# A change to a kernel

A Trainium2 kernel in raw Bass. Each change is traced through the code before it is run; then its result is given, and at the end why.

## The inputs

From the reference program:

~~~python
D_MODEL = 1024
BATCH = 1
SEQ = 512
DEPTH = 1
DEC_BATCH = 8
DEC_SEQ = 4
PAST_LEN = 4096
PAGE_SIZE = 128
S5_WIDTH = D_MODEL // 2
S5_GROUP = 16
S5_GROUPS = S5_WIDTH // S5_GROUP
S5_STATE = 64
MLA_HEADS = 8
QK_NOPE = 64
QK_ROPE = 32
V_DIM = 64
Q_LORA = 384
KV_LORA = 256
ROPE_BASE = 10000.0
Q_BLOCK = 128
D_FF = 2816
NORM_EPS = 1e-6
IN_WIDTH = S5_WIDTH + Q_LORA + KV_LORA + QK_ROPE + 2 * D_MODEL
SPLITS = (S5_WIDTH, S5_WIDTH + Q_LORA, S5_WIDTH + Q_LORA + KV_LORA,
          S5_WIDTH + Q_LORA + KV_LORA + QK_ROPE, S5_WIDTH + Q_LORA + KV_LORA + QK_ROPE + D_MODEL)
kernel_name = "hybrid_s5_mla_macaron_step"
~~~

The reference program's inputs, by name, type and shape:

~~~text
x_prompt: float32 [1, 512, 1024]
x_sample: float32 [8, 4, 1024]
cache_latent: float32 [1, 320, 128, 256]
cache_k_rope: float32 [1, 320, 128, 32]
state_ssm_re: float32 [1, 8, 32, 64]
state_ssm_im: float32 [1, 8, 32, 64]
page_table: int32 [8, 32]
g_ffn1: float32 [1, 1024]
w_ffn1_gate: float32 [1, 1024, 2816]
w_ffn1_up: float32 [1, 1024, 2816]
w_ffn1_down: float32 [1, 2816, 1024]
g_mix: float32 [1, 1024]
w_in: float32 [1, 1024, 3232]
s5_a_re: float32 [1, 32, 64]
s5_a_im: float32 [1, 32, 64]
s5_log_dt: float32 [1, 32]
s5_b_re: float32 [1, 32, 64, 16]
s5_b_im: float32 [1, 32, 64, 16]
s5_c_re: float32 [1, 32, 16, 64]
s5_c_im: float32 [1, 32, 16, 64]
s5_d: float32 [1, 32, 16]
w_glu: float32 [1, 512, 512]
b_glu: float32 [1, 512]
w_a_out: float32 [1, 512, 1024]
g_q: float32 [1, 384]
w_uq: float32 [1, 384, 8, 96]
g_kv: float32 [1, 256]
w_uk: float32 [1, 256, 8, 64]
w_uv: float32 [1, 256, 8, 64]
w_b_out: float32 [1, 512, 1024]
w_out: float32 [1, 1024, 1024]
g_ffn2: float32 [1, 1024]
w_ffn2_gate: float32 [1, 1024, 2816]
w_ffn2_up: float32 [1, 1024, 2816]
w_ffn2_down: float32 [1, 2816, 1024]
g_final: float32 [1024]
~~~

## The kernel

This version passes the check below. Parts that the changes do not touch are left out, as marked.

~~~python
import math
import numpy as np
import concourse.bass as bass
from concourse import mybir
FP = mybir.dt.float32
FR = mybir.dt.float32r
U32 = mybir.dt.uint32
I32 = mybir.dt.int32
ALU = mybir.AluOpType
ACT = mybir.ActivationFunctionType
AX = mybir.AxisListType
P = 128
D_MODEL, SEQ, DEC_BATCH, DEC_SEQ = 1024, 512, 8, 4
NEW = DEC_BATCH * DEC_SEQ
TOK = SEQ + NEW
HALF = TOK // 2
KC = D_MODEL // P
# ... lines 18 to 20 left out
UC = S5_WIDTH // P
ST = S5_GROUPS * S5_STATE // P
SEG = 128
NSEG = SEQ // SEG
H, NOPE, ROPE, VD = 8, 64, 32, 64
Q_LORA, KV_LORA = 384, 256
QC, LC = Q_LORA // P, KV_LORA // P
PAGE, N_PAGES = 128, 32
HT = H * DEC_SEQ
GRP = 4
UNIT = 8
UJ = UNIT // GRP
NKV = 3
UPB = N_PAGES // UNIT
SCALE = float(np.float32((NOPE + ROPE) ** -0.5))
EPS = 1e-6
MASKED = -1e30
WCH = 12
NRAW = 4
# ... lines 40 to 43 left out
def build(nc, a):
# ... lines 45 to 53 left out
        cursor[0] = off + -(-size // 32) * 32
        at(name, shape, dt, off)
        return mem[name]
    def region(size):
        off = cursor[0]
        cursor[0] += size
# ... lines 60 to 65 stand in the diff
    raw = new("raw", [NRAW, WCH, P])
    w_hi = new("w_hi", [2, WCH, P], FR)
    w_lo = new("w_lo", [2, WCH, P], FR)
    ident = new("ident", [P])
    ones = new("ones", [P])
    causal = new("causal", [P])
# ... lines 72 to 74 left out
    gains = new("gains", [4 * KC + LC + QC + 2 * UC])
    G_FFN1, G_MIX, G_FFN2, G_FIN = 0, KC, 2 * KC, 3 * KC
    G_KV = 4 * KC
    G_Q = G_KV + LC
# ... lines 79 to 85 left out
    stat = new("stat", [5, DEC_BATCH * (UPB + 1)])
# ... lines 87 to 98 left out
    x_hi = at("x_hi", [KC, TOK], FR, rx)
# ... lines 100 to 111 left out
    RX, RH, RT, RF = 2 * KC * T4, 2 * max(BLOCKS) * T4, 8 * T4, 229344 - rf
    q = inside("q", [H, TOK], FP, rx, 0, RX)
    u = inside("u", [UC, TOK], FP, rh, 0, RH)
    ckv = inside("ckv", [LC, TOK], FP, rh, 4 * T4, RH)
# ... lines 116 to 119 left out
    w_ukt = inside("w_ukt", [H, KV_LORA], FP, rh, 16 * T4, RH)
# ... lines 121 to 131 left out
    qlat = inside("qlat", [LC, DEC_BATCH, HT], FP, rf, 4096, RF)
    bw = inside("bw", [2, UC, P], FP, rf, 0, RF)
    RING = (NRAW + 4) * WCH * P * 4
# ... lines 135 to 149 left out
    v_new = inside("v_new", [KV_LORA], FP, ring_at, small_at + 4096, RING)
    pt_new = inside("pt_new", [DEC_BATCH * HT], FP, ring_at, small_at + 5120, RING)
    qrep = inside("qrep", [DEC_BATCH, HT], FP, ring_at, small_at + 6144, RING)
    newmask = inside("newmask", [DEC_BATCH * NEW], FP, ring_at, small_at + 7168, RING)
    s_new = inside("s_new", [DEC_BATCH * NEW], FP, ring_at, small_at + 8192, RING)
    p_new = inside("p_new", [DEC_BATCH * NEW], FP, ring_at, small_at + 9216, RING)
# ... lines 156 to 160 left out
    o_n = inside("o_n", [DEC_BATCH, KV_LORA], FP, rh, 7 * T4 + 11264, RH)
# ... lines 162 to 184 left out
    x_s = d[:, 0, :, :]
# ... lines 186 to 195 left out
    S_MIX = 2 * D_FF // P + 2 * KC
# ... lines 197 to 203 left out
    T_Q = S_MIX + 10
# ... lines 205 to 226 left out
    N_FFN1, N_MIX, N_KV, N_Q, N_FFN2, N_FIN = range(6)
    SQ0 = [0, 8, 16, 18, 21, 29]
# ... lines 229 to 233 left out
                return 8 if r < GU[0] or GU[0] + KC <= r < GU[0] + KC + GU[1] else BLOCKS[r >= GU[0] + KC]
        return 6 if S_Q <= s < S_GLU else 8
    def column(v):
        return (UPB + 1) * (v // UPB) + v % UPB + 1
    def halves(ap):
        return ap.rearrange("p (b n) -> p b n", b=2)
# ... lines 240 to 256 stand in the diff
    block.__enter__()
    @block.sync
    def _(sp):
        def load(dst, src, s):
            sp.dma_start(dst, src).then_inc(s, 16)
        def slot(s, pos, src, n, free=True):
            if free:
                sp.wait_ge(S.lo_done, s - NRAW + 1)
            sp.dma_start(raw[:, pos, 0:n, :], src.rearrange("p (c n) -> p c n", n=P)).then_inc(sem["raw_in%d" % pos], 16)
        def slots(s0, src, count, n, first=0):
            assert s0 % NRAW == 0
            whole = count // NRAW
            if whole:
                with sp.Fori(0, whole) as i:
                    for r in range(NRAW):
# ... lines 272 to 281 stand in the diff
        load(s5p[:, 0:3, :], a["s5par"], S.s5_in)
        load(cre[:, :, :], a["cre"], S.s5_in)
        load(cim[:, :, :], a["cim"], S.s5_in)
        load(pt_sb[0:1, :], a["pt_row"], S.pt_in)
        load(gidx[:, :], a["pt_lane"], S.pt_in)
        def ffn_slots(s0, gu, da, db, skip):
# ... lines 288 to 295 left out
        sp.wait_ge(S.tile_done, S_MIX)
# ... lines 297 to 303 left out
        def unit(v, ready=()):
# ... lines 305 to 307 left out
            if v >= NKV:
                sp.wait_ge(S.un_pv, v - NKV + 1)
            for g, page in enumerate(pages):
                load(kv[v % NKV][:, g, :], a["kv_src"][bass.ds(page, 1)].rearrange("a p n -> p (a n)"), sem["unit_in%d" % (v % NKV)])
        sp.wait_ge(S.idx_done, 1)
        sp.wait_ge(S.tile_done, T_Q)
        load(bw[:, :, :, :], a["b_w"], S.b_in)
        unit(0)
        sp.wait_ge(S.tile_done, T_GLU)
# ... lines 317 to 319 left out
        sp.wait_ge(S.q_done, H)
        for v in range(2, DEC_BATCH * UPB):
            unit(v)
            if v == 3:
                sp.wait_ge(S.kvn_done, LC)
                load(a["ckv_out"], ckv[:, :, :], S.kept)
                load(a["krope_out"], krope[0:ROPE, :], S.kept)
        sp.wait_ge(S.nh_done, 1)
        load(a["ssm_s"], n_last[:, :, :, :], S.nls)
        sp.wait_ge(S.h_done, ST)
        sp.wait_ge(S.un_pv, DEC_BATCH * UPB)
        for s in range(S_GLU, S_FFN2):
            slot(s, s % NRAW, a["w_post"][s - S_GLU], 8)
            if s == S_A:
# ... lines 334 to 341 stand in the diff
    def _(act):
        own = [0]
        def link(ins):
            own[0] += 1
            ins.then_inc(S.act_own, 1)
            act.wait_ge(S.act_own, own[0])
        def split_hi(s, tiles, i=0, n=None):
            if s >= S_END:
                return
            n = slot_chunks(s) if n is None else n
            act.wait_ge(sem["raw_in%d" % (s % NRAW)], 16 * (s // NRAW + 1) + 16 * i)
            if tiles is not None:
                act.wait_ge(S.tile_done, tiles)
            nc.scalar.copy(w_hi[:, s % 2, 0:n, :], raw[:, s % NRAW, 0:n, :]).then_inc(S.hi_done, 1)
        def split_next(s):
            split_hi(s, last_tile(s - 2) + 1)
        def square(norm, k, src):
            if k >= 2:
                act.wait_ge(S.sum_done, SUM0[norm] + max(1, k - 2))
            nc.scalar.activation(m_sq[:, k % 2, :], src, ACT.Square).then_inc(S.sq_done, 1)
        def scaled_hi(dst, src, g):
            nc.scalar.activation(dst, src, ACT.Copy, scale=gains[:, g:g + 1]).then_inc(S.xhi_done, 1)
        def root(norm, bank, width):
            act.wait_ge(S.ss_done, norm + 1)
            nc.scalar.activation(halves(rms[:, :]), e[:, bank:bank + 2, 0:HALF], ACT.Sqrt,
                                 bias=lane[:, 1:2], scale=1.0 / width).then_inc(S.rms_done, 1)
        def ffn(s0, t0, f0, norm, g_next, norm_next):
            s, t, f = s0, t0, f0
            for b, nb in enumerate(BLOCKS):
                def gate_up(i, last=False):
                    for r in range(4):
                        n = nb if last and r >= 2 else 8
                        split_hi(s + r + 2, t + r + 1 + 4 * i, i, n)
                        if b == 0 and r == 0 and isinstance(i, int) and i == 0:
                            root(norm, 0, D_MODEL)
                        j = r // 2
                        if r % 2 == 0:
                            act.wait_ge(S.evac, t + r + 1 + 4 * i)
                            nc.scalar.activation(silu[:, j, :], gate[:, j, :], ACT.Silu).then_inc(S.silu_done, 1)
                        else:
                            act.wait_ge(S.hid_done, f + j + 1 + 2 * i)
                            nc.scalar.copy(hid_hi[:, 2 * i + j, :], hid[:, j, :]).then_inc(S.hidh_done, 1)
                gate_up(0)
                if nb // 2 > 2:
                    with act.Fori(1, nb // 2 - 1) as i:
                        gate_up(i)
                gate_up(nb // 2 - 1, last=True)
                s, t, f = s + 2 * nb, t + 2 * nb, f + nb
                if s0 == 0 and b == 0:
                    s5_parameters()
                for m in range(KC):
                    split_hi(s + m + 2, t + m + 1)
                    if b == 1:
                        act.wait_ge(S.evac, t + m + 1)
# ... lines 396 to 401 stand in the diff
            nc.scalar.activation(s5p[:, DT, :], s5p[:, LDT, :], ACT.Exp).then_inc(S.s5_act, 1)
            act.wait_ge(S.s5_dve, 1)
            nc.scalar.activation(s5p[:, MAG, :], s5p[:, TA, :], ACT.Exp).then_inc(S.s5_act, 1)
            act.wait_ge(S.s5_dve, 2)
# ... lines 406 to 419 stand in the diff
            split_hi(t + i + 2, t + i + 1)
            if i == 0:
                root(N_MIX, 0, D_MODEL)
            if i == 3:
                act.wait_ge(S.evac, t + 3)
                for k in range(LC):
                    square(N_KV, k, ckv[:, k, :])
            if i == 5:
                root(N_KV, 2, KV_LORA)
            if i == 7:
                act.wait_ge(S.evac, t + 6)
                act.wait_ge(S.sum_done, SUM0[N_KV] + 1)
                for k in range(QC):
                    square(N_Q, k, cq[:, k, :])
                    nc.scalar.activation(cq_hi[:, k, :], cq[:, k, :], ACT.Copy,
                                         scale=gains[:, G_Q + k:G_Q + k + 1]).then_inc(S.cqh_done, 1)
# ... lines 436 to 439 left out
        act.wait_ge(S.new_nm, 1)
        nc.scalar.activation(p_new[0:HT, :], s_new[0:HT, :], ACT.Exp).then_inc(S.new_exp, 1)
        def unit_exp(v):
            c = column(v)
            act.wait_ge(S.un_nm, v + 1)
# ... lines 445 to 536 left out
    def _(pool):
        own = [0]
        def link(ins):
            own[0] += 1
            ins.then_inc(S.pool_own, 1)
            pool.wait_ge(S.pool_own, own[0])
# ... lines 543 to 549 left out
        def ffn(t0, f0, norm_next):
            t, f = t0, f0
            for b, nb in enumerate(BLOCKS):
                with pool.Fori(0, nb // 2) as i:
                    for j in range(2):
                        pool.wait_ge(S.silu_done, f + j + 1 + 2 * i)
                        pool.wait_ge(S.evac, t + 2 * j + 2 + 4 * i)
                        nc.gpsimd.tensor_tensor(hid[:, j, :], silu[:, j, :], up[:, j, :], ALU.mult).then_inc(S.hid_done, 1)
                        pool.wait_ge(S.hidh_done, f + j + 1 + 2 * i)
                        nc.gpsimd.tensor_tensor(hid_lo[:, 2 * i + j, :], hid[:, j, :],
                                                hid_hi[:, 2 * i + j, :].bitcast(FP), ALU.subtract).then_inc(S.hidl_done, 1)
                t, f = t + 2 * nb + KC, f + nb
                if t0 == 0 and b == 0:
                    phase_table()
                if b == 1:
                    add_squares(norm_next, KC)
# ... lines 566 to 607 left out
        for hd in range(H):
# ... lines 609 to 612 left out
        def sum_in(j):
            pool.wait_ge(S.fwd_done, j + 1)
            nc.gpsimd.tensor_tensor(s_fwd[:, 0, :], s_fwd[:, 0, :], s_fwd[:, 1, :], ALU.add)
            nc.gpsimd.tensor_tensor(s_fwd[:, 2, :], s_fwd[:, 2, :], s_fwd[:, 3, :], ALU.subtract).then_inc(S.in_done, 1)
# ... lines 617 to 623 left out
        def gather(v):
            if v >= DEC_BATCH * UPB:
                return
            if v >= NKR:
                pool.wait_ge(S.un_pe, v - NKR + 1)
            for j in range(UJ):
                n = v * UJ + j
                nc.gpsimd.indirect_dma_start(kr[v % NKR][:, j, :], None, a["kr_src"],
                                             bass.IndirectOffsetOnAxis(ap=gidx32[:, n:n + 1].bitcast(U32), axis=0)
                                             ).then_inc(sem["rope_in%d" % (v % NKR)], 16)
        def sample_step(t):
# ... lines 635 to 646 left out
            nc.gpsimd.tensor_tensor(n_tmp[:, 1], old[1], ai, ALU.mult)
            nc.gpsimd.tensor_tensor(n_tmp[:, 2], old[1], ar, ALU.mult)
            link(nc.gpsimd.tensor_tensor(n_tmp[:, 3], old[0], ai, ALU.mult))
            nc.gpsimd.tensor_tensor(n_tmp[:, 0], n_tmp[:, 0], n_tmp[:, 1], ALU.subtract)
            link(nc.gpsimd.tensor_tensor(n_tmp[:, 2], n_tmp[:, 2], n_tmp[:, 3], ALU.add))
            nc.gpsimd.tensor_tensor(now[0], n_tmp[:, 0], xin[0], ALU.add)
# ... lines 653 to 663 stand in the diff
        for j in range(ST):
            if j == 3:
                pool.wait_ge(S.nx_done, 4)
            if j + 1 < ST:
                sum_in(j + 1)
            sum_out(j)
# ... lines 670 to 673 left out
            if j == 3 * DEC_SEQ:
                nc.gpsimd.tensor_copy(n_last[:, 0], n_h[:, :, 0, DEC_SEQ - 1::DEC_SEQ])
                nc.gpsimd.tensor_copy(n_last[:, 1], n_h[:, :, 1, DEC_SEQ - 1::DEC_SEQ]).then_inc(S.nh_done, 1)
        pool.wait_ge(S.h_done, ST)
        for x, (k, hh) in zip((NTURN, TH, SHALF, DEN), ((KRE, 22), (KIM, 23), (KRE, 23), (KIM, 22))):
            ins = nc.gpsimd.tensor_tensor(s5p[:, x, :], s5p[:, k, :], s5p[:, hh, :], ALU.mult)
        link(ins)
        nc.gpsimd.tensor_tensor(s5p[:, 22, :], s5p[:, NTURN, :], s5p[:, TH, :], ALU.subtract)
        nc.gpsimd.tensor_tensor(s5p[:, 23, :], s5p[:, SHALF, :], s5p[:, DEN, :], ALU.add).then_inc(S.h_last, 1)
        pool.wait_ge(S.ny_pe, 1)
        pool.wait_ge(S.h_last, 1)
        for x in range(2):
            ins = nc.gpsimd.tensor_copy(k_h[NOPE:NOPE + ROPE, x, :], krope[NOPE:NOPE + ROPE, 0:SEQ])
        ins.then_inc(S.krope_cp, 1)
        pool.wait_ge(S.krope_cp, 1)
        for m in range(KC):
            pool.wait_ge(S.evac, T_B + 4 * (m // 2) + 2 + m % 2 + 1)
            if m >= 2:
                pool.wait_ge(S.m_ready, m - 1)
# ... lines 693 to 698 stand in the diff
        def link(ins):
            own[0] += 1
            ins.then_inc(S.dve_own, 1)
            dve.wait_ge(S.dve_own, own[0])
        def split_lo(s, i=0, n=None):
            if s >= S_END:
                return
            n = slot_chunks(s) if n is None else n
            dve.wait_ge(S.hi_done, s + 1 + 4 * i)
            nc.vector.tensor_tensor(w_lo[:, s % 2, 0:n, :], raw[:, s % NRAW, 0:n, :],
                                    w_hi[:, s % 2, 0:n, :].bitcast(FP), ALU.subtract).then_inc(S.lo_done, 1)
# ... lines 710 to 713 left out
        def inverse(norm, dst, link_it=True):
            dve.wait_ge(S.rms_done, norm + 1)
# ... lines 716 to 718 left out
        def scale_out(t, dst, by, lo=0, hi=P):
            dve.wait_ge(S.tile_done, t + 1)
            nc.vector.tensor_tensor(halves(dst), d[lo:hi, t % 2, :, 0:HALF], halves(by[lo:hi, :]), ALU.mult).then_inc(S.evac, 1)
        def ffn(s0, t0, f0, norm, g_next, x_count):
            s, t = s0, t0
            for b, nb in enumerate(BLOCKS):
                def gate_up(i, last=False):
                    for r in range(4):
                        split_lo(s + r + 2, i, nb if last and r >= 2 else 8)
                        if b == 0 and r == 0 and isinstance(i, int) and i == 0:
                            inverse(norm, rstd)
                        dst = (gate, up)[r % 2][:, r // 2, :]
                        dve.wait_ge(S.tile_done, t + r + 1 + 4 * i)
                        nc.vector.tensor_tensor(halves(dst), d[:, r % 2, :, 0:HALF], halves(rstd[:, :]), ALU.mult).then_inc(S.evac, 1)
                if s0 == 0 and b == 1:
                    dve.wait_ge(S.table_done, 1)
                gate_up(0)
                if nb // 2 > 2:
                    with dve.Fori(1, nb // 2 - 1) as i:
                        gate_up(i)
                gate_up(nb // 2 - 1, last=True)
                s, t = s + 2 * nb, t + 2 * nb
                if s0 == 0 and b == 0:
                    s5_parameters()
                for m in range(KC):
                    split_lo(s + m + 2)
                    dve.wait_ge(S.tile_done, t + m + 1)
                    nc.vector.scalar_tensor_tensor(out=halves(h[:, m, :]), in0=dtile(t + m), scalar=0.5, in1=halves(h[:, m, :]),
                                                   op0=ALU.mult, op1=ALU.add).then_inc(S.evac, 1)
                    if b == 1 and g_next is not None:
                        scaled_lo(x_lo[:, m, :], h[:, m, :], g_next + m, x_hi[:, m, :], S.xhi_done, x_count + m + 1, S.x_ready)
                s, t = s + KC, t + KC
        def s5_parameters():
# ... lines 752 to 761 left out
            nc.vector.tensor_scalar(gidx32[:, :], gidx[:, :], float(ROPE), lane[:, 0:1], ALU.mult, ALU.add).then_inc(S.idx_done, 1)
# ... lines 763 to 767 left out
            nc.vector.engine_nop().then_inc(S.s5_dve, 1)
            dve.wait_ge(S.s5_act, 3)
            tt(COST, SHALF, SHALF, ALU.mult)
            link(nc.vector.tensor_scalar(p(COST), p(COST), -2.0, 1.0, ALU.mult, ALU.add))
            nc.vector.engine_nop().then_inc(S.s5_dve, 1)
# ... lines 773 to 777 left out
            link(nc.vector.reciprocal(p(DEN), p(DEN)))
            link(nc.vector.tensor_scalar(p(NR), p(ABR), -1.0, None, ALU.add))
            tt(TA, NR, ARE, ALU.mult)
            tt(TB, ABI, AIM, ALU.mult)
            tt(TA, TA, TB, ALU.add)
            tt(KRE, TA, DEN, ALU.mult)
            tt(TA, ABI, ARE, ALU.mult)
            tt(TB, NR, AIM, ALU.mult)
# ... lines 786 to 798 stand in the diff
        for i in range(10):
            split_lo(t + i + 2)
            if i == 0:
                inverse(N_MIX, rstd)
            scale_out(t + i, dests[i][:, :], rstd)
            if i == 5:
                dve.wait_ge(S.krot_done, 1)
                nc.vector.tensor_copy(halves(krope[:, :]), e[:, 0:2, 0:HALF]).then_inc(S.krope_done, 1)
            if i == 6:
                inverse(N_KV, rkv)
                for c in range(LC):
                    nc.vector.scalar_tensor_tensor(out=ckv[:, c, :], in0=ckv[:, c, :], scalar=gains[:, G_KV + c:G_KV + c + 1],
                                                   in1=rkv[:, :], op0=ALU.mult, op1=ALU.mult).then_inc(S.kvn_done, 1)
# ... lines 812 to 817 left out
        for hd in range(H):
            t = T_Q + hd
            if hd % 2 == 0:
                dve.wait_ge(S.tile_done, t + 1)
            dve.wait_ge(S.tile_done, t + 1)
            if hd >= 2:
                dve.wait_ge(S.q_done, hd - 1)
            nc.vector.tensor_tensor(halves(q[0:NOPE, hd, :]), d[0:NOPE, t % 2, :, 0:HALF], halves(rq[0:NOPE, :]), ALU.mult)
            nc.vector.tensor_tensor(halves(qparts[NOPE:NOPE + ROPE, hd % 2, 0, :]), d[NOPE:NOPE + ROPE, t % 2, :, 0:HALF],
                                    halves(trigq[NOPE:NOPE + ROPE, :]), ALU.mult)
            nc.vector.tensor_tensor(halves(qparts[NOPE:NOPE + ROPE, hd % 2, 1, :]), d[NOPE + ROPE:P, t % 2, :, 0:HALF],
# ... lines 829 to 857 stand in the diff
            c = tcos[:, j:j + 1, :].to_broadcast([P, NSEG, SEG])
            s = tsin[:, j:j + 1, :].to_broadcast([P, NSEG, SEG])
            return c, s
        def forward(j):
            dve.wait_ge(S.x_pe, 2 * j + 2)
            c, s = phases(j)
            xr, xi = seg(x_s[:, 0, :]), seg(x_s[:, 1, :])
            nc.vector.tensor_tensor(seg(s_fwd[:, 0, :]), xr, c, ALU.mult)
# ... lines 866 to 871 stand in the diff
                if j >= 1:
                    dve.wait_ge(S.bwd_done, j)
            mag = s5p[:, MAG, j:j + 1].to_broadcast([P, SEG])
            for g in segments:
                lo, hi = g * SEG, (g + 1) * SEG
                for x in range(2):
                    ins = nc.vector.tensor_tensor_scan(s_rot[:, x, lo:hi], mag, s_fwd[:, 2 * x, lo:hi],
                                                       0.0 if g == 0 else carry[:, 2 + x:3 + x], ALU.mult, ALU.add)
                if g == NSEG - 1:
                    ins.then_inc(S.rot_done, 1)
                    dve.wait_ge(S.rot_done, j + 1)
# ... lines 883 to 888 left out
        def backward(j):
            if j >= 1:
                dve.wait_ge(S.h_done, j)
# ... lines 892 to 896 left out
            nc.vector.tensor_tensor(seg(s_bwd[:, 3, :]), si, c, ALU.mult).then_inc(S.bwd_done, 1)
        def add_skip(c):
            dve.wait_ge(S.y_pe, 4 * c + 4)
            nc.vector.scalar_tensor_tensor(out=y[:, c, 0:SEQ], in0=u[:, c, 0:SEQ], scalar=gains[:, DSKIP + c:DSKIP + c + 1],
                                           in1=y_s, op0=ALU.mult, op1=ALU.add).then_inc(S.skip_done, 1)
        def unit_max(v):
            c = column(v)
            one, before = slice(c, c + 1), slice(c - 1, c)
            dve.wait_ge(S.un_pe, v + 1)
            link(nc.vector.tensor_reduce(stat[:, 2, one], e[:, v % 2, 0:UJ * PAGE], AX.X, ALU.max, negate=True))
            link(nc.vector.tensor_tensor(stat[:, 0, one], stat[:, 2, one], stat[:, 0, before], ALU.min))
            nc.vector.tensor_tensor(stat[:, 2, one], stat[:, 0, one], stat[:, 0, before], ALU.subtract).then_inc(S.un_nm, 1)
        def unit_add(v):
            c, b = column(v), v // UPB
            one, before = slice(c, c + 1), slice(c - 1, c)
            dve.wait_ge(S.un_pv, v + 1)
            nc.vector.scalar_tensor_tensor(out=stat[:, 4, one], in0=stat[:, 4, before], scalar=stat[:, 3, one],
                                           in1=stat[:, 1, one], op0=ALU.mult, op1=ALU.add)
            nc.vector.scalar_tensor_tensor(out=o_n[:, b, :], in0=o_n[:, b, :], scalar=stat[:, 3, one],
                                           in1=e[:, 3, 0:KV_LORA], op0=ALU.mult, op1=ALU.add).then_inc(S.un_o, 1)
        def aside(v):
            if v < 4:
                dve.wait_ge(S.nx_pe, v + 1)
                nc.vector.tensor_copy(n_x[:, v::4, :, :], new_p.rearrange("p (c x n) -> p c x n", c=UC, x=2)).then_inc(S.nx_done, 1)
            elif v % UPB == 1 and v // UPB + 1 < DEC_BATCH:
# ... lines 922 to 928 stand in the diff
            if v % 2 == 0:
                scan(j, range(NSEG // 2))
            elif j + 1 < ST:
                forward(j + 1)
            if v + 1 < DEC_BATCH * UPB:
                unit_max(v + 1)
# ... lines 935 to 943 left out
        nc.vector.tensor_scalar(s5p[:, NR, 0:8], stat[:, 0, last], -1.0, None, ALU.mult).then_inc(S.c_max, 1)
        add_skip(UC - 1)
        dve.wait_ge(S.ny_pe, 1)
        for c in range(UC):
            ins = nc.vector.scalar_tensor_tensor(out=y[:, c, SEQ:TOK], in0=u[:, c, SEQ:TOK], scalar=gains[:, DSKIP + c:DSKIP + c + 1],
                                                 in1=y_n[:, c * NEW:(c + 1) * NEW], op0=ALU.mult, op1=ALU.add)
        ins.then_inc(S.ny_done, 1)
# ... lines 951 to 1010 left out
        def attended(hd):
            dve.wait_ge(S.o_pe, 4 * hd + 4)
            lo = VD * (hd % 2)
# ... lines 1014 to 1051 left out
        def merged_lo(m):
            dve.wait_ge(S.mh_done, m + 1)
            nc.vector.scalar_tensor_tensor(out=m_lo[:, m, :], in0=merged[:, m % 2, :], scalar=0.5, in1=m_hi[:, m, :].bitcast(FP),
                                           op0=ALU.mult, op1=ALU.subtract).then_inc(S.m_ready, 1)
# ... lines 1056 to 1067 left out
        merged_lo(KC - 2)
        merged_lo(KC - 1)
        for m in range(KC):
            t = T_OUT + m
            split_lo(S_OUT + m + 2)
            dve.wait_ge(S.tile_done, t + 1)
            nc.vector.tensor_tensor(halves(h[:, m, :]), dtile(t), halves(h[:, m, :]), ALU.add).then_inc(S.evac, 1)
# ... lines 1075 to 1083 stand in the diff
        def products(par, pos, c0, nk, xh, xl, m=P, wait_x=None, value=0, columns=(0, 1)):
            for k in range(nk):
                if wait_x is not None:
                    pe.wait_ge(wait_x, value + k + 1)
                for w, x in ((w_hi, xh), (w_hi, xl), (w_lo, xh)):
                    for b in columns:
                        first = k == 0 and x is xh and w is w_hi
# ... lines 1091 to 1093 left out
        def tile(s, t, pos, c0, nk, xh, xl, i_s=0, i_t=0, free=True, **kw):
            pe.wait_ge(S.lo_done, s + 1 + i_s)
            if free:
                pe.wait_ge(S.evac, t - 1 + i_t)
            products(t % 2, pos, c0, nk, xh, xl, **kw).then_inc(S.tile_done, 1)
        def column_sums(norm, bank, before=None):
            if before is not None:
                pe.wait_ge(*before)
            pe.wait_ge(S.sum_done, SUM0[norm + 1] if norm < N_FIN else SUM0[N_FIN] + KC - 1)
            for b in range(2):
                ins = mm(e[:, bank + b, 0:HALF], ones[:, :], m_sum[:, b * HALF:(b + 1) * HALF], start=True, stop=True)
            ins.then_inc(S.ss_done, 1)
        def ffn(s0, t0, f0, norm, x_count, before):
            s, t, f = s0, t0, f0
            for b, nb in enumerate(BLOCKS):
                wx = dict(wait_x=S.x_ready, value=x_count) if b == 0 else {}
                tile(s, t, 0, 0, KC, x_hi, x_lo, free=t > 0, **wx)
                if b == 0:
                    column_sums(norm, 0, before)
                tile(s + 1, t + 1, 1, 0, KC, x_hi, x_lo)
                with pe.Fori(1, nb) as i:
                    for r in range(2):
                        tile(s + r, t + r, r, 0, KC, x_hi, x_lo, i_s=2 * i, i_t=2 * i)
                s, t, f = s + 2 * nb, t + 2 * nb, f + nb
                tile(s, t, 0, 0, nb, hid_hi, hid_lo, wait_x=S.hidl_done, value=f - nb)
                tile(s + 1, t + 1, 1, 0, nb, hid_hi, hid_lo)
                with pe.Fori(1, KC // 2) as i:
# ... lines 1121 to 1128 stand in the diff
            tile(t + i, t + i, i % 2, 0, KC, x_hi, x_lo, **wx)
            if i == 0:
                column_sums(N_MIX, 0, (S.rms_done, N_FFN1 + 1))
            if i == 4:
                pe.wait_ge(S.ktrig_done, 1)
                pe.wait_ge(S.rms_done, N_MIX + 1)
                for b in range(2):
                    ins = mm(e[:, b, 0:HALF], ropesum[0:2 * ROPE, :], ktrig[0:2 * ROPE, b * HALF:(b + 1) * HALF], start=True, stop=True)
                ins.then_inc(S.krot_done, 1)
# ... lines 1138 to 1173 stand in the diff
                pe.wait_ge(S.skip_done, j // 4)
            pe.wait_ge(S.h_done, j + 1)
            mm(y_s[lo:lo + 32, :], kc[:, 0, j, :], s_h[:, j % 2, 0, :], start=True, stop=False)
            mm(y_s[lo:lo + 32, :], kc[:, 1, j, :], s_h[:, j % 2, 1, :], start=False, stop=True).then_inc(S.y_pe, 1)
        def unit_scores(v):
            b, x = v // UPB, v % 2
            pe.wait_ge(sem["unit_in%d" % (v % NKV)], 16 * UNIT * (v // NKV + 1))
            pe.wait_ge(sem["rope_in%d" % (v % NKR)], 16 * UJ * (v // NKR + 1))
            if v >= 2:
                pe.wait_ge(S.un_exp, v - 1)
            for c in range(LC):
                for g in range(GRP):
                    mm(e[32 * g:32 * g + 32, x, 0:UJ * PAGE], qlat[:, c, b, :], kv[v % NKV][:, g::GRP, c * PAGE:(c + 1) * PAGE],
                       start=c == 0, stop=False)
            for g in range(GRP):
                ins = mm(e[32 * g:32 * g + 32, x, 0:UJ * PAGE], qrep[32 * g:32 * g + 32, b, :], kr[v % NKR][32 * g:32 * g + 32, :, :],
                         start=False, stop=True)
            ins.then_inc(S.un_pe, 1)
        def unit_turn(v):
            pe.wait_ge(S.un_exp, v + 1)
            if v >= 1:
                pe.wait_ge(S.un_pt, v)
            for j in range(UJ):
                ins = mm(e[:, 2, j * P:(j + 1) * P], p_n[:, v % 2, j * P:(j + 1) * P], ident[:, :], start=True, stop=True)
            ins.then_inc(S.un_t, 1)
        def unit_values(v):
            pe.wait_ge(S.un_pt, v + 1)
            if v >= 1:
                pe.wait_ge(S.un_o, v)
# ... lines 1203 to 1206 left out
            ins.then_inc(S.un_pv, 1)
        def aside(v):
            if v < 4:
                if v:
                    pe.wait_ge(S.nx_done, v)
                rows = slice(32 * v, 32 * v + 32)
                for c in range(UC):
                    for x in range(2):
                        o = (2 * c + x) * NEW
                        ins = mm(new_p[:, o:o + NEW], bw[rows, x, c, :], u[rows, c, SEQ:TOK], start=True, stop=True)
                ins.then_inc(S.nx_pe, 1)
            elif v % UPB == 1 and v // UPB + 1 < DEC_BATCH:
                b = v // UPB + 1
                pe.wait_ge(S.nx_done, 4)
                pe.wait_ge(S.new_done, b)
# ... lines 1222 to 1235 stand in the diff
            ins = new_values(b, e[0:HT, 1, b * KV_LORA:(b + 1) * KV_LORA])
        ins.then_inc(S.new_pv, 1)
        pe.wait_ge(S.new_done, 2)
        for v in range(DEC_BATCH * UPB):
            j = v // 2
            unit_turn(v)
# ... lines 1242 to 1244 left out
            if v:
                pe.wait_ge(S.un_pt, v)
# ... lines 1247 to 1253 left out
            if v:
                pe.wait_ge(S.un_o, v)
            keep_warm(e[:, 3, :], 256)
            unit_values(v)
        pe.wait_ge(S.nh_done, 1)
        pe.wait_ge(S.new_done, DEC_BATCH)
        for j in range(ST):
            lo = 32 * (j % 4)
# ... lines 1262 to 1293 left out
        for hd in range(H):
            lo = VD * (hd % 2)
# ... lines 1296 to 1322 left out
        def values(n):
            hd, i = n // 4, n % 4
            lo = VD * (hd % 2)
# ... lines 1326 to 1458 left out
def kernel(**inputs):
# ... lines 1460 to 1469 left out
    y, ckv, kr = tokens(r["y_out"]), tokens(r["ckv_out"]), r["krope_out"].T
    split = lambda v: (v[:SEQ].reshape(1, SEQ, -1), v[SEQ:].reshape(DEC_BATCH, DEC_SEQ, -1))
# ... lines 1472 to 1477 left out
~~~

## The check

Each version is built for the chip and then run in the instruction-level simulator with its race detector on. The run must end, and the outputs must be finite and agree with the reference within bounds. A version can fail by a data race, a semaphore race, a deadlock, NaN or inf, wrong values, a read of memory that it has not written, or a refusal by the build. The simulator fills memory that was never written with NaN and refuses most reads of bytes that still belong to an earlier tile. The race detector takes semaphore waits and drains, with what follows from them, as order. Queue order serves between TensorE's matmuls and transposes, except in the row-tile case below; on another engine it does not order a compute instruction's write after an earlier compute instruction's read, whatever the distance. It also counts as data races, when nothing orders them, two engines on one PSUM bank and 32-partition quadrant, reads included; two matmuls from different row tiles of one tiling mode into one bank and quadrant; and two Pool instructions in which different Q7 cores both read or both write the same 16 partitions, the cores being counted from each operand's start partition. A wait on an engine's compute instruction covers its earlier compute instructions. Most reads of SBUF or PSUM bytes last written under another tensor's name are refused, padding included.

## Change 1, to the kernel above

~~~diff
--- before.py
+++ after.py
@@ -60,6 +60,7 @@
         return off
     T4 = TOK * 4
     POOL = a["kv_src"].shape[0]
+    DVE_Y = 5
     h = new("h", [KC, TOK])
     rstd = new("rstd", [TOK])
     ring_at = cursor[0]
@@ -240,17 +241,17 @@
     def dtile(t):
         return d[:, t % 2, :, 0:HALF]
     sem_names = (["raw_in%d" % i for i in range(NRAW)] + ["unit_in%d" % i for i in range(NKV)] + ["rope_in%d" % i for i in range(len(kr))] +
-                 """x_in consts_in s5_in pt_in mixw_in braw_in h0_in mask_in stores
-                 hi_done lo_done tile_done evac sq_done sum_done ss_done rms_done rstd_done xhi_done x_ready
-                 silu_done hid_done hidh_done hidl_done s5_act s5_dve s5_pool table_done idx_done
-                 ktrig_done krot_done krope_done kvn_done cqh_done cq_ready trigq_done q_done
-                 qlat_pe qlat_done kept new_s new_nm new_exp new_t new_pt new_pv new_done skip_done b_in nx_pe nx_done nh_own nh_done
-                 x_pe fwd_done in_done scan_own rot_done bwd_done h_done y_pe h_last
+                 """x_in0 x_in1 x_in2 x_in3 gains_in consts_in s5_in pt_in mixw_in h0_in mask_in stores
+                 hi_done lo_done tile_done evac sq_done sum_done ss_done rms_done xhi_done x_ready
+                 silu_done hid_done hidh_done hidl_done s5_act s5_dve table_done idx_done
+                 ktrig_done krot_done krope_done kvn_done cqh_done cq_ready q_done
+                 qlat_pe qlat_done kept new_s new_nm new_exp new_t new_pt new_pv new_done skip_done b_in nx_pe nx_done nh_done
+                 x_pe fwd_done in_done rot_done bwd_done h_done y_pe h_last
                  krope_cp s_pe nm_done exp_done diag_done dve_own t_pe pt_done o_pe o_done
-                 un_pe un_sn un_nm un_exp un_t un_pt un_pv un_o vnew_pe vnew_done
+                 un_pe un_nm un_exp un_t un_pt un_pv un_o  vnew_done
                  c_t c_max c_b c_f c_lt c_w c_o c_olat c_u c_ot
                  oh_done o_ready gelu_done zh_done z_ready glu_act zg_done gh_done g_ready
-                 gate_done prods merged_done mh_done m_ready y_out nls c_olat_sb c_uv ny_pe ny_done act_own pool_own""".split())
+                 gate_done merged_done mh_done m_ready rstd_fin gain_done y_dve y_pool o_clear nls c_olat_sb c_uv ny_pe ny_done act_own pool_own""".split())
     sem = {n: nc.alloc_semaphore(n) for n in sem_names}
     S = type("Sems", (), sem)
     block = nc.Block()
@@ -272,10 +273,10 @@
                         slot(s0 + r + NRAW * i, r, src[first + r + NRAW * i], n)
             for r in range(whole * NRAW, count):
                 slot(s0 + r, r % NRAW, src[first + r], n)
-        load(h[:, :, :], a["x"], S.x_in)
-        load(gains[:, :], a["gains"], S.consts_in)
-        for r in range(NRAW):
-            slot(r, r, a["w_gu1"][r], 8, free=False)
+        load(gains[:, :], a["gains"], S.gains_in)
+        for i in range(4):
+            load(h[:, 2 * i:2 * i + 2, :], a["x"][:, 2 * i:2 * i + 2, :], sem["x_in%d" % i])
+            slot(i, i, a["w_gu1"][i], 8, free=False)
         for dst, src in ((ones, "ones"), (ident, "ident"), (causal, "causal"), (ropesum, "ropesum"),
                          (groupsum, "groupsum"), (trig, "trig"), (lane, "lane")):
             load(dst[:, :], a[src], S.consts_in)
@@ -334,8 +335,11 @@
                 sp.wait_ge(S.h_last, 1)
                 load(a["ssm_p"], s5p[:, 22:24, :], S.stores)
         ffn_slots(S_FFN2, "w_gu2", "w_d2a", "w_d2b", 0)
-        for m in range(KC):
-            sp.wait_ge(S.y_out, m + 1)
+        for m in (0, 1, DVE_Y, 2, 3, DVE_Y + 1, 4, DVE_Y + 2):
+            if m < DVE_Y:
+                sp.wait_ge(S.y_dve, m + 1)
+            else:
+                sp.wait_ge(S.y_pool, m - DVE_Y + 1)
             load(a["y_out"][:, m, :], h[:, m, :], S.stores)
         sp.wait_ge(S.stores, 16 * (1 + KC))
     @block.scalar
@@ -396,6 +400,10 @@
                         square(norm_next, m, h[:, m, :])
                         if g_next is not None:
                             scaled_hi(x_hi[:, m, :], h[:, m, :], g_next + m)
+                        else:
+                            act.wait_ge(S.sq_done, SQ0[N_FIN] + m + 1)
+                            nc.scalar.activation(h[:, m, :], h[:, m, :], ACT.Copy,
+                                                 scale=gains[:, G_FIN + m:G_FIN + m + 1]).then_inc(S.gain_done, 1)
                 s, t = s + KC, t + KC
         def s5_parameters():
             act.wait_ge(S.s5_in, 48)
@@ -406,14 +414,15 @@
             nc.scalar.activation(s5p[:, SINT, :], s5p[:, TH, :], ACT.Sin)
             nc.scalar.activation(s5p[:, SHALF, :], s5p[:, TH, :], ACT.Sin, scale=0.5).then_inc(S.s5_act, 1)
             nc.scalar.mul(cim[:, :, :], cim[:, :, :], -1.0).then_inc(S.s5_act, 1)
-        act.wait_ge(S.x_in, 16)
-        act.wait_ge(S.consts_in, 128)
-        split_hi(0, None)
+        act.wait_ge(S.gains_in, 16)
         for k in range(KC):
+            if k % 2 == 0:
+                act.wait_ge(sem["x_in%d" % (k // 2)], 16)
+            scaled_hi(x_hi[:, k, :], h[:, k, :], G_FFN1 + k)
+            if k < 2:
+                split_hi(k, None)
             square(N_FFN1, k, h[:, k, :])
-            scaled_hi(x_hi[:, k, :], h[:, k, :], G_FFN1 + k)
-            if k == 0:
-                split_hi(1, None)
+        act.wait_ge(S.consts_in, 112)
         ffn(0, 0, 0, N_FFN1, G_MIX, N_MIX)
         t = S_MIX
         for i in range(10):
@@ -653,11 +662,12 @@
             link(nc.gpsimd.tensor_tensor(now[1], n_tmp[:, 2], xin[1], ALU.add))
         pool.wait_ge(S.idx_done, 1)
         pool.wait_ge(S.tile_done, T_GLU)
+        nc.gpsimd.memset(o_n[:, :, :], 0.0).then_inc(S.o_clear, 1)
+        sum_in(0)
         gather(0)
         gather(1)
-        sum_in(0)
         gather(2)
-        pool.wait_ge(S.new_t, 1)
+        pool.wait_ge(S.new_pt, 1)
         for v in range(OWN_KR, NKR):
             gather(v)
         pool.wait_ge(S.h0_in, 16)
@@ -693,6 +703,10 @@
             nc.gpsimd.tensor_tensor(merged[:, m % 2, :], a_branch[:, m, :], b_branch[:, m % 2, :], ALU.add).then_inc(S.merged_done, 1)
         add_squares(N_FFN2, KC)
         ffn(T_FFN2, D_FF // P, N_FIN)
+        pool.wait_ge(S.gain_done, KC)
+        pool.wait_ge(S.rstd_fin, 1)
+        for m in range(DVE_Y, KC):
+            nc.gpsimd.tensor_tensor(h[:, m, :], h[:, m, :], rstd[:, :], ALU.mult).then_inc(S.y_pool, 1)
     @block.vector
     def _(dve):
         own = [0]
@@ -786,13 +800,14 @@
             tt(TA, TA, TB, ALU.subtract)
             tt(KIM, TA, DEN, ALU.mult)
             nc.vector.engine_nop().then_inc(S.s5_dve, 1)
-        dve.wait_ge(S.x_in, 16)
-        dve.wait_ge(S.consts_in, 128)
-        split_lo(0)
+        dve.wait_ge(S.gains_in, 16)
         for k in range(KC):
+            if k % 2 == 0:
+                dve.wait_ge(sem["x_in%d" % (k // 2)], 16)
             scaled_lo(x_lo[:, k, :], h[:, k, :], G_FFN1 + k, x_hi[:, k, :], S.xhi_done, k + 1, S.x_ready)
-            if k == 0:
-                split_lo(1)
+            if k < 2:
+                split_lo(k)
+        dve.wait_ge(S.consts_in, 112)
         ffn(0, 0, 0, N_FFN1, G_MIX, KC)
         t = S_MIX
         dests = [kraw, ckv[:, 0, :], ckv[:, 1, :], cq[:, 0, :], cq[:, 1, :], cq[:, 2, :]] + [u[:, c, :] for c in range(UC)]
@@ -829,29 +844,6 @@
                                     halves(trigq[NOPE + ROPE:P, :]), ALU.mult).then_inc(S.evac, 1)
             if hd % 2 == 1 and hd // 2 + 2 < H // 2:
                 split_lo(S_Q + hd // 2 + 2)
-        dve.wait_ge(S.qlat_pe, 1)
-        for c in range(LC):
-            nc.vector.tensor_copy(qlat[:, c].rearrange("p b (h t) -> p h b t", h=H),
-                                  e[:, 0, c * 256:(c + 1) * 256].rearrange("p (h b t) -> p h b t", h=H, b=DEC_BATCH))
-        nc.vector.tensor_copy(qrep[:, :, :], e[:, 1, 0:256].rearrange("p (b n) -> p b n", b=DEC_BATCH)).then_inc(S.qlat_done, 1)
-        nc.vector.memset(stat[:, 0, 0::UPB + 1], -MASKED)
-        nc.vector.memset(stat[:, 4, 0::UPB + 1], 0.0)
-        nc.vector.memset(o_n[:, :, :], 0.0)
-        dve.wait_ge(S.mask_in, 16)
-        dve.wait_ge(S.new_s, 1)
-        by_batch = s_new[0:HT, :].rearrange("p (b n) -> p b n", b=DEC_BATCH)
-        link(nc.vector.tensor_tensor(s_new[0:HT, :], e[0:HT, 0, 0:DEC_BATCH * NEW], newmask[0:HT, :], ALU.add))
-        link(nc.vector.tensor_reduce(stat[0:HT, 0, 0::UPB + 1], by_batch, AX.X, ALU.max, negate=True))
-        nm = stat[0:HT, 0, 0::UPB + 1].rearrange("p (b o) -> p b o", o=1).to_broadcast([HT, DEC_BATCH, NEW])
-        nc.vector.tensor_tensor(by_batch, by_batch, nm, ALU.add).then_inc(S.new_nm, 1)
-        dve.wait_ge(S.vnew_pe, 1)
-        nc.vector.tensor_copy(v_new[0:NEW, :], e[0:NEW, 3, 0:KV_LORA]).then_inc(S.vnew_done, 1)
-        dve.wait_ge(S.new_exp, 1)
-        nc.vector.tensor_reduce(stat[0:HT, 4, 0::UPB + 1], p_new[0:HT, :].rearrange("p (b n) -> p b n", b=DEC_BATCH), AX.X, ALU.add)
-        dve.wait_ge(S.new_t, 1)
-        nc.vector.tensor_copy(pt_new[0:NEW, :], e[0:NEW, 2, 0:DEC_BATCH * HT]).then_inc(S.new_pt, 1)
-        dve.wait_ge(S.new_pv, 1)
-        nc.vector.tensor_copy(o_n[0:HT, 0:2, :].rearrange("p b n -> p (b n)"), e[0:HT, 1, :]).then_inc(S.new_done, 2)
         def seg(ap):
             return ap.rearrange("p (s n) -> p s n", s=NSEG)
         def phases(j):
@@ -866,6 +858,29 @@
             nc.vector.tensor_tensor(seg(s_fwd[:, 1, :]), xi, s, ALU.mult)
             nc.vector.tensor_tensor(seg(s_fwd[:, 2, :]), xi, c, ALU.mult)
             nc.vector.tensor_tensor(seg(s_fwd[:, 3, :]), xr, s, ALU.mult).then_inc(S.fwd_done, 1)
+        forward(0)
+        dve.wait_ge(S.qlat_pe, 1)
+        for c in range(LC):
+            nc.vector.tensor_copy(qlat[:, c].rearrange("p b (h t) -> p h b t", h=H),
+                                  e[:, 0, c * 256:(c + 1) * 256].rearrange("p (h b t) -> p h b t", h=H, b=DEC_BATCH))
+        nc.vector.tensor_copy(qrep[:, :, :], e[:, 1, 0:256].rearrange("p (b n) -> p b n", b=DEC_BATCH)).then_inc(S.qlat_done, 1)
+        nc.vector.memset(stat[:, 0, 0::UPB + 1], -MASKED)
+        nc.vector.memset(stat[:, 4, 0::UPB + 1], 0.0)
+        dve.wait_ge(S.mask_in, 16)
+        dve.wait_ge(S.new_s, 1)
+        by_batch = s_new[0:HT, :].rearrange("p (b n) -> p b n", b=DEC_BATCH)
+        link(nc.vector.tensor_tensor(s_new[0:HT, :], e[0:HT, 3, 0:DEC_BATCH * NEW], newmask[0:HT, :], ALU.add))
+        link(nc.vector.tensor_reduce(stat[0:HT, 0, 0::UPB + 1], by_batch, AX.X, ALU.max, negate=True))
+        nm = stat[0:HT, 0, 0::UPB + 1].rearrange("p (b o) -> p b o", o=1).to_broadcast([HT, DEC_BATCH, NEW])
+        nc.vector.tensor_tensor(by_batch, by_batch, nm, ALU.add).then_inc(S.new_nm, 1)
+        nc.vector.tensor_copy(v_new[0:NEW, :], e[0:NEW, 3, 256:256 + KV_LORA]).then_inc(S.vnew_done, 1)
+        dve.wait_ge(S.new_exp, 1)
+        nc.vector.tensor_reduce(stat[0:HT, 4, 0::UPB + 1], p_new[0:HT, :].rearrange("p (b n) -> p b n", b=DEC_BATCH), AX.X, ALU.add)
+        dve.wait_ge(S.new_t, 1)
+        nc.vector.tensor_copy(pt_new[0:NEW, :], e[0:NEW, 2, 0:DEC_BATCH * HT]).then_inc(S.new_pt, 1)
+        dve.wait_ge(S.o_clear, 1)
+        dve.wait_ge(S.new_pv, 1)
+        nc.vector.tensor_copy(o_n[0:HT, 0:2, :].rearrange("p b n -> p (b n)"), e[0:HT, 1, :]).then_inc(S.new_done, 2)
         def scan(j, segments):
             if segments[0] == 0:
                 dve.wait_ge(S.in_done, j + 1)
@@ -922,7 +937,6 @@
                 b = v // UPB + 1
                 dve.wait_ge(S.new_pv, b)
                 nc.vector.tensor_copy(o_n[0:HT, b, :], new_p[0:HT, :]).then_inc(S.new_done, 1)
-        forward(0)
         unit_max(0)
         for v in range(DEC_BATCH * UPB):
             j = v // 2
@@ -1075,9 +1089,10 @@
             scaled_lo(x_lo[:, m, :], h[:, m, :], G_FFN2 + m, x_hi[:, m, :], S.xhi_done, 3 * KC + m + 1, S.x_ready)
         ffn(S_FFN2, T_FFN2, D_FF // P, N_FFN2, None, 0)
         inverse(N_FIN, rstd)
-        for m in range(KC):
-            nc.vector.scalar_tensor_tensor(out=h[:, m, :], in0=h[:, m, :], scalar=gains[:, G_FIN + m:G_FIN + m + 1],
-                                           in1=rstd[:, :], op0=ALU.mult, op1=ALU.mult).then_inc(S.y_out, 1)
+        nc.vector.engine_nop().then_inc(S.rstd_fin, 1)
+        dve.wait_ge(S.gain_done, KC)
+        for m in range(DVE_Y):
+            nc.vector.tensor_tensor(h[:, m, :], h[:, m, :], rstd[:, :], ALU.mult).then_inc(S.y_dve, 1)
     @block.tensor
     def _(pe):
         mm = nc.tensor.matmul
@@ -1121,8 +1136,7 @@
                     for r in range(2):
                         tile(s + r, t + r, r, 0, nb, hid_hi, hid_lo, i_s=2 * i, i_t=2 * i)
                 s, t = s + KC, t + KC
-        pe.wait_ge(S.consts_in, 128)
-        ffn(0, 0, 0, N_FFN1, 0, None)
+        ffn(0, 0, 0, N_FFN1, 0, (S.consts_in, 112))
         t = S_MIX
         for i in range(10):
             wx = dict(wait_x=S.x_ready, value=KC) if i == 0 else {}
@@ -1138,36 +1152,43 @@
                 column_sums(N_KV, 2)
             if i == 8:
                 column_sums(N_Q, 2, (S.rms_done, N_KV + 1))
+        def state_inputs(j, x):
+            if j >= 1:
+                pe.wait_ge(S.fwd_done, j)
+            lo, c = 32 * (j % 4), j // 4
+            mm(x_s[:, x, :], bw[lo:lo + 32, x, c, :], u[lo:lo + 32, c, 0:SEQ], start=True, stop=True).then_inc(S.x_pe, 1)
+        def latent_queries(hd):
+            pe.wait_ge(S.evac, T_Q + hd + 1)
+            for c in range(LC):
+                mm(e[:, 0, c * 256 + hd * NEW:c * 256 + (hd + 1) * NEW], w_ukt[0:NOPE, hd, c * P:(c + 1) * P],
+                   q[0:NOPE, hd, SEQ:TOK], start=True, stop=True)
+        pe.wait_ge(S.mixw_in, 48)
         for hd in range(H):
             wx = dict(wait_x=S.cq_ready, value=0) if hd == 0 else {}
             tile(S_Q + hd // 2, T_Q + hd, (S_Q + hd // 2) % 2, 3 * (hd % 2), QC, cq_hi, cq_lo, **wx)
-        pe.wait_ge(S.mixw_in, 48)
-        pe.wait_ge(S.evac, T_Q + H)
-        pe.wait_ge(S.krope_done, 1)
-        for c in range(LC):
-            for hd in range(H):
-                mm(e[:, 0, c * 256 + hd * NEW:c * 256 + (hd + 1) * NEW], w_ukt[0:NOPE, hd, c * P:(c + 1) * P],
-                   q[0:NOPE, hd, SEQ:TOK], start=True, stop=True)
+            if hd == 0:
+                pe.wait_ge(S.krope_done, 1)
+            if hd >= 2:
+                latent_queries(hd - 2)
+        latent_queries(H - 2)
+        latent_queries(H - 1)
+        pe.wait_ge(S.b_in, 16)
+        state_inputs(0, 0)
+        state_inputs(0, 1)
         pe.wait_ge(S.q_done, H)
         mm(e[:, 1, 0:256], ropesum[NOPE:NOPE + ROPE, :],
            q[NOPE:NOPE + ROPE, :, SEQ:TOK].rearrange("p h (b t) -> p b h t", b=DEC_BATCH), start=True, stop=True).then_inc(S.qlat_pe, 1)
         pe.wait_ge(S.qlat_done, 1)
         for b in range(DEC_BATCH):
-            o = e[0:HT, 0, b * NEW:(b + 1) * NEW]
+            o = e[0:HT, 3, b * NEW:(b + 1) * NEW]
             for c in range(LC):
                 mm(o, qlat[:, c, b, :], ckv[:, c, SEQ:TOK], start=c == 0, stop=False)
             ins = mm(o, qrep[0:ROPE, b, :], krope[0:ROPE, SEQ:TOK], start=False, stop=True)
+        for c in range(LC):
+            ins = mm(e[0:NEW, 3, 256 + c * P:256 + (c + 1) * P], ckv[:, c, SEQ:TOK], ident[:, :], start=True, stop=True)
         ins.then_inc(S.new_s, 1)
-        for c in range(LC):
-            ins = mm(e[0:NEW, 3, c * P:(c + 1) * P], ckv[:, c, SEQ:TOK], ident[:, :], start=True, stop=True)
-        ins.then_inc(S.vnew_pe, 1)
         def new_values(b, out):
             return mm(out, pt_new[0:NEW, b * HT:(b + 1) * HT], v_new[0:NEW, :], start=True, stop=True)
-        def state_inputs(j, x):
-            if j >= 1:
-                pe.wait_ge(S.fwd_done, j)
-            lo, c = 32 * (j % 4), j // 4
-            mm(x_s[:, x, :], bw[lo:lo + 32, x, c, :], u[lo:lo + 32, c, 0:SEQ], start=True, stop=True).then_inc(S.x_pe, 1)
         def outputs(j):
             lo = 32 * (j % 4)
             if j % 4 == 0 and j:
@@ -1222,14 +1243,11 @@
                 new_values(b, new_p[0:HT, :]).then_inc(S.new_pv, 1)
         def keep_warm(out, columns):
             mm(out[:, 512 - columns:512], ident[:, :], trig[:, 0:columns], start=True, stop=True)
-        pe.wait_ge(S.b_in, 16)
-        state_inputs(0, 0)
-        state_inputs(0, 1)
+        unit_scores(0)
         pe.wait_ge(S.new_exp, 1)
         for b in range(DEC_BATCH):
             ins = mm(e[0:NEW, 2, b * HT:(b + 1) * HT], p_new[0:HT, b * NEW:(b + 1) * NEW], ident[0:HT, 0:HT], start=True, stop=True)
         ins.then_inc(S.new_t, 1)
-        unit_scores(0)
         pe.wait_ge(S.vnew_done, 1)
         pe.wait_ge(S.new_pt, 1)
         for b in range(2):
~~~

### Trace

1. Hunks in order.
- Names: `DVE_Y = 5`; semaphores `x_in0..3`, `gains_in`, `rstd_fin`, `gain_done`, `y_dve`, `y_pool`, `o_clear` arrive; `x_in`, `y_out`, `vnew_pe` and several others go.
- SP head: `gains` first, then `h` in four pairs interleaved with raw slots 0..3.
- SP tail: eight stores in a new order.
- ACT: final gain applied in place on `h`; start loop reordered; `consts_in` 112.
- Pool: `o_n` memset, `sum_in(0)` before the gathers, `new_pt` in place of `new_t`, final multiply for m = 5..7.
- DVE: start loop; `forward(0)` before the `qlat` copies; new scores read from bank 3 of `e`; final multiply for m = 0..4.
- PE: constants wait moved into `column_sums`; `latent_queries` interleaved with query tiles; `state_inputs(0)` earlier; scores and `v_new` in bank 3; `unit_scores(0)` earlier.

2. Load counts. `consts_in` now gets seven loads, 7*16 = 112, which matches every printed wait. `gains_in` has one load, each `x_in` one. All are waits for full totals, so no partial DMA count is taken as completion. The Trainium skill (DMA: Bandwidth & Descriptors) says that only the full increment means landed; these waits have that form.

3. Start loop, k = 0: ACT waits `gains_in` and `x_in0`, writes `x_hi[0]`, copies slot 0 to `w_hi`, squares. DVE waits `xhi_done` 1, then `split_lo(0)` waits `hi_done` 1. k = 1 is the same with slot 1. At k = 2 `square` waits for one Pool sum, which needs squares 0 and 1, both issued. At k = 7 it needs five sums, from squares already issued. PE tile 0 waits `lo_done` 1 and `x_ready` up to 8. No cycle. Does anything read a constant early? `lane` is first used by ACT in `root`, after 112. `ones` is first used in `column_sums`, after `pe.wait_ge(*before)`. DVE waits 112 before `ffn`. Pool reaches `phase_table` after `silu_done`, which follows ACT's constants wait. Closed.

4. Final gain. `square(N_FIN, m)` reads `h[m]`, then the Copy overwrites it on the same engine. Is the write ordered after the read? `act.wait_ge(S.sq_done, SQ0[N_FIN] + m + 1)`: m = 0 gives 30, and squares before it number 8+8+2+3+8 = 29, so 30 is this square; m = 7 gives 37. The DVE write of `h[m]` precedes through `evac`. The wait covers the hazard.

5. Output multiply. DVE and Pool both wait `gain_done` 8. Pool needs `rstd`: `inverse(N_FIN, rstd)` is followed by an `engine_nop` that increments `rstd_fin`. The body of `inverse` is left out in part, but a completed later DVE compute instruction covers the earlier compute ones under the check. DVE's own read of `rstd` depends on `link_it=True`, the default. DVE writes 0..4 and Pool 5..7, disjoint SBUF columns; both tensors are legal for Pool. SP order 0,1,5,2,3,6,4,7 waits `y_dve` 1..5 and `y_pool` 1..3, each reachable; `stores` reaches 16*9 = 144.

6. Query tiles and bank 0. `mixw_in` 48 now precedes tile 70. SP's hidden mix loads stand before its `tile_done` T_Q wait, so they cannot sensibly need a query tile; the lines themselves are left out. At hd = 0, `krope_done` is waited after the tile, so DVE's copy out of `e[:, 0:2]` is finished before any latent matmul. hd = 2: `latent_queries(0)` waits `evac` 71; hd = 7: head 5 waits 76; then heads 6 and 7 wait 77 and 78. Each writes its own 32 columns of bank 0 in one start/stop matmul. PSUM page of the Trainium skill: `first_mm` clears bits and not data, so finished columns stay. DVE reads bank 0 only after `qlat_pe`. Closed.

7. `state_inputs(0, *)` writes `d[:, 0]`, both banks. T_Q = 60+10 = 70, so tiles 70, 72, 74, 76 used it; `evac` 78 was waited by `latent_queries(7)`. `bw` is covered by `b_in` 16, and `u` by the same evac. K is 32 rows, and the next rope matmul goes to bank 1 of `e`, a different bank.

8. Order of `forward(0)`. DVE waits `x_pe` 2; PE needs `b_in` and `evac` 78; SP's `bw` load needs `tile_done` 70 and `idx_done`. None needs a later DVE instruction. Then `qlat_pe` needs `q_done` 8 from Pool, whose head loop precedes its new block. Pool's `sum_in(0)` needs `fwd_done` 1 only. No deadlock. Could `s_fwd` cover bytes still in use, for instance `qparts` that Pool reads for head 7? Its allocation is left out, so this stays unestablished. The query weights, `cq_hi` and `cq_lo` are finished by then: `x_pe` comes after tile 77 and the latent matmuls on PE.

9. `o_n` memset on Pool. Offset is 7*2176+11264 = 26496, length 8192, end 34688; `w_ukt` starts at 34816, so they do not meet. Pool waits `tile_done` T_GLU, placed after the query tiles; what PE read for queries in this range is finished then. DVE's first write waits `o_clear`, so memset precedes `o_n[0:HT, 0:2]`, and `unit_add` follows on DVE. Whether another live buffer shares that range is not printed. The removed DVE memset has no other waiter.

10. Bank 3. The score groups take columns 0..255, opened and closed one batch at a time; `v_new` takes 256..511, exactly to the bank's end. Earlier use was the N_Q sums, whose ACT read precedes the query evacuation through `rms_done`. `new_s` now sits on the last of the ten groups' matmuls, so DVE reads no bank that PE is still writing, which also makes the removed `vnew_pe` wait unnecessary. PE next touches bank 3 in the loop, after `vnew_done` 1 and `new_done` 2.

11. `unit_scores(0)` writes bank 0. Old contents were copied out under `qlat_done`, and the new scores no longer live there. It needs `rope_in0` 32: `gather(0)` follows `sum_in(0)`, before the `new_pt` wait, so it is issued. Then PE does the transposes in bank 2 after `new_exp`, DVE gives `new_pt`, and Pool goes on to the extra gathers. `new_pt` also covers DVE's read of `p_new`, a stronger wait than `new_t`. `new_values(0)` and `(1)` write bank 1, where `qrep` was already copied; `unit_scores` for v = 1 follows `new_done` 2. Closed.

12. Dropped names such as `trigq_done` have no printed use left; a hidden use cannot be judged. Weighing: every printed wait is reachable and each PSUM bank change has an ordering wait. The riskiest new access is the early write of `s_fwd` by `forward(0)`, closed as far as printed by `x_pe` 2 behind `evac` 78; next the `o_n` memset, closed by `o_clear` and the T_GLU wait. The remaining doubt is unseen overlap, which would be a data race where nothing orders the accesses. The forecast is a pass.

Verdict before the run: it passes the check (chance of passing: 79 in 100).

### Result

The version passed the check.

## Why change 1 passed

A near version failed with a data race:

~~~text
RaceCondition: Single-core race (core 0)
WRITE(kr5_129) without proper synchronization with prior op READ(p_new_123) which is DVE instruction #241, but this WRITE is only synchronized with DVE instructions through #239. The current op is SDMA packets on SWDGE queue 0 (qPoolDynamic) engines 0,1,2,3,4,5,6,7,8,9,10,11,12,13,14,15 (#10 on engine 0).
Prior Instruction I-5197 : DVE TensorReduce wait:S[new_exp]>=1 out=[dt.float32@stat_66_set+160:[[200, 32], [5, 8]]] in=[dt.float32@p_new_123_set:[[256, 32], [32, 8], [1, 32]]] op=AluOpType.add axis=AxisListType.X 
[cut]
~~~

From that version to this one:

~~~diff
--- before.py
+++ after.py
@@ -668,5 +668,5 @@
         gather(1)
         gather(2)
-        pool.wait_ge(S.new_t, 1)
+        pool.wait_ge(S.new_pt, 1)
         for v in range(OWN_KR, NKR):
             gather(v)
~~~

The likeliest break was the reuse of `p_new`'s bytes. The message names the pair: the DMA write into `kr5` and the DVE `TensorReduce` of `p_new`; where `kr` lies is left out.

In the earlier kernel the wait was also `new_t`. It served because Pool ran `sum_in(0)` first, and `forward(0)` came after the reduce on DVE, so `fwd_done` 1 covered that read. The change moves `forward(0)` ahead of the reduce, so `fwd_done` 1 no longer covers it.

`new_t` comes from the PE transposes. They wait `new_exp`, which goes back to DVE only through `new_nm`. The reduce also waits `new_exp`, so it runs beside the transposes. The message fits: DVE is ordered through #239, likely the `new_nm` add, while the reduce is #241.

`pool.wait_ge(S.new_pt, 1)` waits on the DVE copy issued after the reduce. By the check, a wait on an engine's compute instruction covers its earlier compute instructions; the copy itself waits `new_t`, so the PE reads of `p_new` are covered too. The deciding rule, that a write needs semaphore order after an earlier read by another engine, comes from the check and the message. The architecture page of the Trainium skill likewise says engines synchronise only through semaphores.

On a chip. No chip run of this version is shown, and a pass in the simulator leaves that open.

The trace in hindsight. Step 11 decided it: `new_pt` "also covers DVE's read of `p_new`, a stronger wait than `new_t`". It did not say that the gathers overwrite `p_new`, nor that moving `forward(0)` removed the old cover by `fwd_done`.

Step 6 is false at "Each writes its own 32 columns": with `LC` 2, a head writes two blocks of 32, 64 columns, in two matmuls.

Steps 6, 8 and 9 leaned on left-out lines: the mix loads, the place of `s_fwd`, the value of T_GLU and the neighbours of `o_n`. The simulator's pass settles those doubts for the simulator. Step 12 ranked the `s_fwd` write first, while the near version broke at the gathers.

To carry over. When a producer such as `forward(0)` is moved earlier on its queue, check which later reads its semaphore used to cover, and whether DMA writes that reuse those bytes still wait for the reader.
